# A change to a kernel

A Trainium2 kernel in raw Bass. Each change is traced through the code before it is run; then its result is given, and at the end why.

## The inputs

From the reference program:

~~~python
D_MODEL = 1024
BATCH = 1
SEQ = 256
DEPTH = 2
N_MIXERS = 2
N_HGRN_LAYERS = (DEPTH + 1) // 2
N_DSA_LAYERS = DEPTH // 2
HGRN_EXPAND = 128
HGRN_HEADS = D_MODEL // HGRN_EXPAND
HGRN_DK = HGRN_EXPAND
HGRN_DV = D_MODEL // HGRN_HEADS
HGRN_CHUNK = 32
ATT_HEADS = 16
ATT_HEAD_DIM = D_MODEL // ATT_HEADS
ATT_KV_HEADS = 2
ATT_GROUP = ATT_HEADS // ATT_KV_HEADS
IDX_HEADS = 8
IDX_HEAD_DIM = 64
TOPK_MAX = 256
Q_BLOCK = 128
DSA_SPLITS = (ATT_HEADS * ATT_HEAD_DIM, ATT_KV_HEADS * ATT_HEAD_DIM, ATT_KV_HEADS * ATT_HEAD_DIM,
              IDX_HEADS * IDX_HEAD_DIM, IDX_HEAD_DIM, IDX_HEADS)
DSA_IN_WIDTH = sum(DSA_SPLITS)
REL_BUCKETS = 32
REL_MAX_DIST = 128
D_FF = 2816
CONV_WIDTH = 3
EPS = 1e-6
NEG_BIG = -1e30
TINY = 1e-30
N_EVEN = (DEPTH + 1) // 2
N_ODD = DEPTH // 2
N_NORMS = 6
D_FF_2 = ((8 * D_MODEL // 3 + 127) // 128) * 128
FFN_RES = 0.5
SB_HEADS = 8
SB_HEAD_DIM = 64
SB_WIDTH = SB_HEADS * SB_HEAD_DIM
SB_BLOCK = 128
CONV_CH = D_MODEL // 2
def setup_inputs(seed=0):
    out = dict(first_inputs(seed))
    for name, value in second_inputs(seed + 1).items():
        if name != "x":
            out[name + "_2"] = value
    return out
def setup_inputs(seed=0):
    import zlib
    import numpy as np
    out = dict(_drawn_inputs(seed))
    spreads = {}
    factors = {'gla_b_gate_2': 8.0}
    for name, (base, spread) in spreads.items():
        noise = np.random.default_rng([zlib.crc32(name.encode()), seed]).standard_normal(out[name].shape)
        drawn = base * np.exp(spread * noise) if base else spread * noise
        out[name] = __import__('jax').numpy.asarray(drawn.astype(out[name].dtype))
    for name, factor in factors.items():
        out[name] = (out[name] * factor).astype(out[name].dtype)
    return out
~~~

## The kernel

This version passes the check below. Parts that the changes do not touch are left out, as marked.

~~~python
from contextlib import ExitStack
import math
import numpy as np
import concourse.bass as bass
from concourse import mybir
F32 = mybir.dt.float32
F32R = mybir.dt.float32r
BF16 = mybir.dt.bfloat16
U8 = mybir.dt.uint8
ALU = mybir.AluOpType
ACT = mybir.ActivationFunctionType
AX_X = mybir.AxisListType.X
P = 128
D = 1024
SEQ = 256
NTB = SEQ // P
NK = D // P
FF = 2816
SLAB = 256
NF = FF // SLAB
RING = 4
# ... lines 22 to 24 left out
TINY = 1e-30
LN_EDGE = 2.0 ** -60
HG_HEADS = 8
GLA_HEADS = 4
# ... lines 29 to 34 left out
GLA_TAU = 16.0
SOFTPLUS_EDGE = 20.0
CONV_CHUNKS = 4
# ... lines 38 to 44 stand in the diff
AT_BANKS = [0, 1, 6]
IDENT, CAUSAL, STRICT, TRI, ONES, ONEHOT, ZEROS = 0, 128, 256, 384, 512, 640, 1024
CONST_COLS = ZEROS + 512
# ... lines 48 to 68 left out
class Tally:
    def __init__(self):
        self.n = {}
    def __call__(self, sem, more=1):
        self.n[sem] = self.n.get(sem, 0) + more
        return self.n[sem]
class Uses:
    def __init__(self):
        self.uses = [0] * RING
        self.dmas = [0] * RING
    def take(self, slot, dmas=1):
        u = self.uses[slot]
        self.uses[slot] += 1
        self.dmas[slot] += 16 * dmas
        return u, self.dmas[slot]
    def skip(self, slot, n):
        self.uses[slot] += n
        self.dmas[slot] += 16 * n
def build(nc, A, out):
    with ExitStack() as ctx:
        def sb(name, shape, dt=F32):
            return ctx.enter_context(nc.sbuf_tensor(name, shape, dt))
        def sem(name):
            return ctx.enter_context(nc.semaphore(name))
        raw = [sb(f"raw{s}", [P, 2048]) for s in range(RING)]
        w_hi = [sb(f"w_hi{s}", [P, 2048], F32R) for s in range(RING)]
        w_lo = [sb(f"w_lo{s}", [P, 2048], F32R) for s in range(RING)]
# ... lines 96 to 98 left out
        xn = sb("xn", [P, NTB, D])
# ... lines 100 to 102 left out
        level_mask = sb("level_mask", [P, len(LEVELS), P], U8)
# ... lines 104 to 107 left out
        ps = ctx.enter_context(nc.psum_tensor("ps", [P, 8, 512], F32))
        bias_dram = nc.dram_tensor("bias_rows", (ATT_HEADS, P, DISTS), F32, kind="Internal").ap()
        ident = const[:, IDENT:IDENT + P]
        zeros = const[:, ZEROS:ZEROS + 512]
# ... lines 112 to 120 left out
        one_minus_lb = small[:, 80:88]
# ... lines 122 to 128 left out
        def words(a, n):
            return arena[:, a:a + n]
        proj = words(0, 16 * 512).rearrange("p (s n) -> p s n", n=512)
# ... lines 132 to 138 left out
        for name, src in [
            ("attn_norm", A["attn_norm"].rearrange("l (c p) -> (l c) p", p=P)),
            ("ffn_norm", A["ffn_norm"].rearrange("l (c p) -> (l c) p", p=P)),
            ("hgrn_gate_norm", A["hgrn_gate_norm"]),
            ("hgrn_lower_bounds", A["hgrn_lower_bounds"].rearrange("l (c p) -> (l c) p", p=P)),
            ("norm_g_2", A["norm_g_2"].rearrange("l g (c p) -> (l g c) p", p=P)),
# ... lines 145 to 152 left out
        ]:
            row_of[name] = n_rows
            done, n = 0, src.shape[0]
            while done < n:
                k = min(n - done, P - n_rows % P)
                row_src.append((n_rows % P, n_rows // P, k, src[done:done + k, :]))
                done += k
# ... lines 160 to 166 stand in the diff
        w_gate = words(14336, 512)
        def col(name, i=0):
            c = row_of[name] + i
            return cols[:, c:c + 1]
        raw_full = [sem(f"raw_full{s}") for s in range(RING)]
        hi_done = [sem(f"hi_done{s}") for s in range(RING)]
        slab_ready = [sem(f"slab_ready{s}") for s in range(RING)]
        slab_used = [sem(f"slab_used{s}") for s in range(RING)]
        x_in = [sem(f"x_in{tb}") for tb in range(NTB)]
        zeros_set, first_in, rows_in, tables_in = sem("zeros_set"), sem("first_in"), sem("rows_in"), sem("tables_in")
# ... lines 177 to 183 left out
        proj_free = [sem(f"proj_free{s}") for s in range(RING)]
        up_half = sem("up_half")
        half_done = sem("half_done")
        conv_in = [sem(f"conv_in{b}") for b in range(2)]
        tap_done = [sem(f"tap_done{b}") for b in range(2)]
        conv_done = [sem(f"conv_done{b}") for b in range(2)]
        silu_done = [sem(f"silu_done{b}") for b in range(2)]
        gt_done = [sem(f"gt_done{b}") for b in range(2)]
        gt_hi = [sem(f"gt_hi{b}") for b in range(2)]
# ... lines 193 to 204 stand in the diff
        sb_z, sb_min, sb_ln, sb_sp, sb_rest, sb_w, sb_pv = (
            sem("sb_z"), sem("sb_min"), sem("sb_ln"), sem("sb_sp"), sem("sb_rest"), sem("sb_w"), sem("sb_pv"))
        cv_tap, cv_turn, cv_ms, cv_std, cv_norm, cv_back, cv_silu = (
            sem("cv_tap"), sem("cv_turn"), sem("cv_ms"), sem("cv_std"), sem("cv_norm"), sem("cv_back"), sem("cv_silu"))
        stored = sem("stored")
        block = ctx.enter_context(nc.Block())
        def col_slab(w, c0, n=SLAB):
            return w[:, bass.ds(c0, n)].rearrange("(c p) n -> p c n", p=P)
        def row_slab(w, r0):
            return w[bass.ds(r0, SLAB), :].rearrange("(c p) n -> p c n", p=P)
        def raw_cols(s, a=0, n=SLAB):
            return raw[s][:, :].rearrange("p (c n) -> p c n", c=NK)[:, :, a:a + n]
# ... lines 217 to 222 left out
        hgrn_in, hgrn_out = A["hgrn_w_in"][0], A["hgrn_w_out"][0]
        dsa_in, dsa_out = A["dsa_w_in"][0], A["dsa_w_out"][0]
        hyb_in, hyb_out = A["hyb_w_in_2"][0], A["hyb_w_out_2"][0]
        gla_in, gla_out = A["gla_w_in_2"][0], A["gla_w_out_2"][0]
        DSA_K, DSA_V, DSA_QI, DSA_KI, DSA_W = 1024, 1152, 1280, 1792, 1856
# ... lines 228 to 241 stand in the diff
                q=words(0, 2048).rearrange("p (c t) -> p c t", t=SEQ), k=words(2048, 512).rearrange("p (c t) -> p c t", t=SEQ),
                qi=words(2560, 1024).rearrange("p (c t) -> p c t", t=SEQ), ki=words(3584, SEQ),
                v=words(3584 + SEQ, SEQ).rearrange("p (b n) -> p b n", b=NTB), w=words(4096, 16),
# ... lines 245 to 248 left out
                mask=words(6144, 512).rearrange("p (b s) -> p b s", b=2),
                a=words(6656, 1536).rearrange("p (b s) -> p b s", b=6), pt=words(15360, 1024).rearrange("p (b s) -> p b s", b=4))
        def hyb_views():
            return dict(
                q=words(0, 1024).rearrange("p (c t) -> p c t", t=SEQ), k_all=words(1024, 1024),
                k=words(1024, 1024).rearrange("p (c t) -> p c t", t=SEQ),
                gate=words(3072, 1024).rearrange("p (s c t) -> p s c t", s=2, t=SEQ),
# ... lines 256 to 259 left out
        def halves(t, m):
            v = t.rearrange("p (n two m) -> p n two m", two=2, m=m)
            return v[:, :, 0, :], v[:, :, 1, :]
# ... lines 263 to 266 left out
        def _(sp):
            ring = Uses()
            def load(slot, pieces):
                u, _ = ring.take(slot, len(pieces))
                sp.wait_ge(slab_ready[slot], u + 1)
                for dst, src in pieces:
                    sp.dma_start(dst, src).then_inc(raw_full[slot], 16)
            def load_four_columns(w, c0, n):
                with sp.Fori(0, n) as i:
                    for s in range(RING):
                        sp.wait_ge(slab_ready[s], i + (ring.uses[s] + 1))
                        sp.dma_start(raw_cols(s), col_slab(w, i * (RING * SLAB) + (c0 + s * SLAB))).then_inc(raw_full[s], 16)
                for s in range(RING):
                    ring.skip(s, n)
# ... lines 281 to 283 left out
            def load_ffn(f):
# ... lines 285 to 287 left out
                with sp.Fori(0, NF - 1) as i:
                    sp.wait_ge(slab_ready[0], i + (ring.uses[0] + 1))
                    sp.dma_start(raw_cols(0), col_slab(up, i * SLAB + SLAB)).then_inc(raw_full[0], 16)
                    sp.wait_ge(slab_ready[1], i + (ring.uses[1] + 1))
                    sp.dma_start(raw_cols(1), col_slab(up, i * SLAB + (FF + SLAB))).then_inc(raw_full[1], 16)
                    sp.wait_ge(slab_ready[2], i + (ring.uses[2] + 1))
                    sp.dma_start(raw_rows(2), row_slab(down, i * SLAB)).then_inc(raw_full[2], 16)
                for s in range(3):
                    ring.skip(s, NF - 1)
                load(3, [(raw_rows(3), row_slab(down, (NF - 1) * SLAB))])
# ... lines 298 to 310 stand in the diff
            load(0, [(raw_cols(0, 0, 64), ki), (raw_cols(0, 64, 64), ki), (raw_cols(0, P, P), col_slab(dsa_in, DSA_V, P))])
            load(1, [(raw_cols(1), col_slab(dsa_in, DSA_QI))])
            load(2, [(raw_cols(2), col_slab(dsa_in, DSA_QI + SLAB))])
# ... lines 314 to 337 left out
        def _(pool):
            ring = Uses()
# ... lines 340 to 343 left out
            def low_one(slot):
                u, _ = ring.take(slot)
                low(slot, u)
            def low_four(n):
                with pool.Fori(0, n) as i:
                    for s in range(RING):
                        low(s, i + ring.uses[s])
                for s in range(RING):
                    ring.skip(s, n)
            def low_ffn():
                low_one(0)
                low_one(1)
                with pool.Fori(0, NF - 1) as i:
                    low(2, i + ring.uses[2])
                for s in range(3):
# ... lines 359 to 372 stand in the diff
            pool.wait_ge(bias_in, 16)
            dsa = dsa_views()
            for tb in range(NTB):
# ... lines 376 to 378 left out
                for g in range(0, ATT_HEADS, 4):
                    S = (tb + 1) * P
                    dst = bias_x[:, g:g + 4, :] if tb else dsa["bias_0"][:, g:g + 4, :]
                    pool.tensor_tensor(dst, bias_x[:, g:g + 4, SEQ - S:SEQ],
                                       dsa["mask"][:, tb, 0:S].unsqueeze(1).broadcast_to([P, 4, S]), ALU.add).then_inc(at_bias, 1)
# ... lines 384 to 388 left out
            low_one(0)
            low_one(1)
            low_four(1)
# ... lines 392 to 398 stand in the diff
            ring, want = Uses(), Tally()
            products_done = 4
            made = [0] * RING
            def link(ins):
                ins.then_inc(act_step, 1)
                act.wait_ge(act_step, want(act_step))
            def high(slot, u, full):
                act.wait_ge(raw_full[slot], full)
                act.wait_ge(slab_used[slot], u + 1)
                act.activation(w_hi[slot][:, :], raw[slot][:, :], ACT.Copy).then_inc(hi_done[slot], 1)
            def high_one(slot, dmas=1):
                high(slot, *ring.take(slot, dmas))
            def high_four(n):
                with act.Fori(0, n) as i:
                    for s in range(RING):
                        high(s, i + ring.uses[s], i * 16 + (ring.dmas[s] + 16))
                for s in range(RING):
                    ring.skip(s, n)
            def all_copied():
                for s in range(RING):
                    act.wait_ge(proj_free[s], made[s] + 1)
            def evacuate(s, dst, scale=1.0, func=ACT.Copy):
                act.wait_ge(slab_used[s], ring.uses[s] + 1)
                ins = act.activation(dst, ps[:, 4 + s, :], func, scale=scale).then_inc(proj_free[s], 1)
                made[s] += 1
                return ins
# ... lines 425 to 438 left out
            def split_turned(gains):
                for c in range(NK):
                    if c % 2 == 0:
                        act.wait_ge(turned, want(turned))
                    act.activation(x_hi[:, c, :], ps[:, 4 + c // 2, c % 2 * SEQ:c % 2 * SEQ + SEQ], ACT.Copy,
                                   scale=gains[c]).then_inc(x_hi_done, 1)
# ... lines 445 to 461 left out
            def ffn(conv, f_conv, f):
# ... lines 463 to 485 left out
                def split(b, i, last):
# ... lines 487 to 489 left out
                    dst = x_hi if last else g_hi
# ... lines 491 to 515 left out
            p0, t, k, src = row_src[0]
            act.dma_start(rows[p0:p0 + k, t, :], src).then_inc(first_in, 16)
# ... lines 518 to 523 left out
            high_one(0)
            act.wait_ge(cols_ready, 1)
# ... lines 526 to 546 stand in the diff
                    act.activation(la["sq"][tb], ps[:, 2 * tb:2 * tb + 2, :].rearrange("p b n -> p (b n)"), ACT.Square)\
                        .then_inc(la_sq, 1)
# ... lines 549 to 558 stand in the diff
            act.wait_ge(bias_vec_done, 1)
            link(act.activation(bias_vec[0:ATT_HEADS, :], ps[0:ATT_HEADS, 2, 0:DISTS], ACT.Copy, scale=-1.0))
            act.dma_start(bias_dram, bias_vec[0:ATT_HEADS, :].unsqueeze(1).broadcast_to([ATT_HEADS, P, DISTS]))\
                .then_inc(bias_out, 16)
# ... lines 563 to 579 stand in the diff
            norm("ffn_norm", 0, 1)
            ffn(True, 0, 0)
# ... lines 582 to 609 left out
            def exps(n):
                S = (n // ATT_HEADS + 1) * P
# ... lines 612 to 633 left out
            for l in range(2):
# ... lines 635 to 698 left out
                else:
# ... lines 700 to 707 left out
                    ins.then_inc(gate_x, 1)
                    act.wait_ge(gate_x, 1)
# ... lines 710 to 717 stand in the diff
                rms_product()
                updates += 1
# ... lines 720 to 723 left out
                if l == 0:
                    high_one(0)
                    high_one(1)
                rms_product()
# ... lines 728 to 734 stand in the diff
            def link(ins):
                ins.then_inc(dve_step, 1)
                dve.wait_ge(dve_step, want(dve_step))
            def flat(bank, n=1):
                return ps[:, bank:bank + n, :].rearrange("p b n -> p (b n)")
            def copy_product(s, at, parts=(P, 512), scale=1.0):
                used[s] += 1
                made[s] += 1
                dve.wait_ge(slab_used[s], used[s] + 1)
                dst, src = arena[0:parts[0], at:at + parts[1]], ps[0:parts[0], 4 + s, 0:parts[1]]
                dve.tensor_scalar(dst, src, scale, None, ALU.mult).then_inc(proj_free[s], 1)
# ... lines 746 to 748 left out
            def copy_four(n, at):
                with dve.Fori(0, n) as i:
                    for s in range(RING):
                        dve.wait_ge(slab_used[s], i + (used[s] + 2))
                        dve.tensor_copy(arena[:, bass.ds(i * 2048 + (at + s * 512), 512)], ps[:, 4 + s, :]).then_inc(proj_free[s], 1)
                for s in range(RING):
                    used[s] += n
                    made[s] += n
# ... lines 757 to 794 left out
            def add_normed_product(half):
                dve.wait_ge(gain_in, want(gain_in, 16))
                for tb in range(NTB):
                    product_done(tb)
                    mean_square(tb)
                    dve.tensor_tensor(xn[:, tb, 0:512], flat(2 * tb), gain_row[:, 0:512], ALU.mult).then_inc(y_gained, 1)
                    r = inverse_root(tb, half)
                    dve.tensor_tensor(xn[:, tb, 512:1024], flat(2 * tb + 1), gain_row[:, 512:1024], ALU.mult).then_inc(y_gained, 1)
                    dve.wait_ge(y_gained, want(y_gained, 2))
                    dve.scalar_tensor_tensor(h[:, tb, :], xn[:, tb, :], r, h[:, tb, :], ALU.mult, ALU.add).then_inc(h_ready, 1)
# ... lines 805 to 810 stand in the diff
                    def low(slot):
                        dve.wait_ge(hi_done[slot], i + (used[slot] + 2))
                        dve.tensor_tensor(w_lo[slot][:, :], raw[slot][:, :], w_hi[slot][:, :].bitcast(F32), ALU.subtract)\
                            .then_inc(slab_ready[slot], 1)
                    if not last:
                        low(0)
                    if conv:
                        for b in range(2):
                            bank = ps[:, 4 + 2 * odd + b, :]
                            def tap(g, k):
                                shift = 2 - k
                                c = i * 2 + (row_of["ffn_conv_w"] + f_conv * 132 + k * 44 + g * 22 + b)
                                dst = ff_c[:, b, g, shift:SEQ]
# ... lines 824 to 847 left out
                body(NF - 1, 0, True)
                used[0] += NF
                used[1] += NF
# ... lines 851 to 910 stand in the diff
                    dve.wait_ge(la_sq, want(la_sq))
                    link(dve.tensor_reduce(head_ssq[:, a:z], la["sq"][tb].rearrange("p (h d) -> p h d", d=dv), AX_X, ALU.add))
                    dve.tensor_scalar(head_ms[:, a:z], head_ssq[:, a:z], 1.0 / dv, EPS, ALU.mult, ALU.add).then_inc(la_ms, 1)
# ... lines 914 to 930 left out
            for s in range(RING):
                dve.sem_inc(slab_ready[s], 1)
                dve.sem_inc(slab_used[s], 1)
                dve.sem_inc(proj_free[s], 1)
            for b in range(2):
                dve.sem_inc(gt_done[b], 1)
# ... lines 937 to 945 stand in the diff
            lb_col = cols[:, row_of["hgrn_lower_bounds"]:row_of["hgrn_lower_bounds"] + NK]
            dve.tensor_tensor(lb_a, lb_col, lb_col, ALU.subtract).then_inc(lb_step, 1)
            dve.wait_ge(lb_step, 2)
            link(dve.reciprocal(lb_a, lb_b))
# ... lines 950 to 972 stand in the diff
            ffn(True, 0, 0)
            add_product(norm_block)
# ... lines 975 to 985 left out
            for tb in range(NTB):
                S = (tb + 1) * P
                score = dsa["score"][:, tb, 0:S]
                for hd in range(IDX_HEADS):
                    w = dsa["w_scaled"][:, tb * IDX_HEADS + hd:tb * IDX_HEADS + hd + 1]
                    bank, at = (2 * (1 + hd // 4) + hd % 2, hd // 2 % 2) if tb else (hd % 2, hd // 2)
# ... lines 992 to 999 left out
            for tb in range(NTB):
                S = (tb + 1) * P
# ... lines 1002 to 1004 left out
                rest, src = dsa["rest"][:, 0:S], score
                for _ in range(TOP_K // 8):
                    link(dve.max(top8, src))
                    link(dve.match_replace(rest, top8, src, TAKEN))
                    src = rest
                mask = dsa["mask"][:, tb, 0:S]
# ... lines 1011 to 1014 left out
            def logits(n):
                tb, hd = divmod(n, ATT_HEADS)
                S = (tb + 1) * P
                slot = n % 6
# ... lines 1019 to 1025 left out
            def copy_turned(n):
                S = (n // ATT_HEADS + 1) * P
# ... lines 1028 to 1059 left out
            for l in range(2):
# ... lines 1061 to 1064 left out
                if l == 0:
# ... lines 1066 to 1085 left out
                    def convolve(n):
                        for _ in range(n):
# ... lines 1088 to 1090 left out
                            src, dst, w = hyb["pad"][:, c, k:k + SEQ], hyb["co"][:, c, :], col("conv_dw_w_2", k * 4 + c)
# ... lines 1092 to 1129 left out
                    for tb in range(NTB):
                        dve.tensor_scalar(xn[:, tb, 0:512], ps[:, 6 + tb, :], ln_mv[:, 2 * tb:2 * tb + 1], ln_rstd[:, tb:tb + 1],
                                          ALU.subtract, ALU.mult).then_inc(cv_norm, 1)
# ... lines 1133 to 1137 left out
                else:
                    la = gla_views()
# ... lines 1140 to 1157 stand in the diff
                norm("norm_g_2", l * 6 + 4)
                ffn(False, 0, 3 + 2 * l)
                add_normed_product(True)
        @block.tensor
        def _(pe):
            used, made, want = [0] * RING, [0] * RING, Tally()
# ... lines 1164 to 1187 left out
            def token_slab(s):
                return tokens(s, 4 + s, 0, SLAB, 0)
            def project_four(how, n, fresh=None):
                with pe.Fori(0, n) as i:
                    for s in range(RING):
                        pe.wait_ge(slab_ready[s], i + (used[s] + 2))
                        pe.wait_ge(proj_free[s], i + (made[s] + 1))
                        (how(s) if s or fresh is None else how(s, fresh)).then_inc(slab_used[s], 1)
                for s in range(RING):
                    used[s] += n
                    made[s] += n
# ... lines 1199 to 1206 left out
            def half_token_slab(s, tb):
                if tb == 0:
                    begin(s)
                ins = tokens(s, 4 + s, 0, SLAB, 0, [tb])
                if tb == NTB - 1:
                    ins.then_inc(slab_used[s], 1)
            def all_copied():
                for s in range(RING):
                    pe.wait_ge(proj_free[s], made[s] + 1)
# ... lines 1216 to 1251 left out
            def ffn(f):
# ... lines 1253 to 1266 left out
                def down(s, u, i, last):
# ... lines 1268 to 1277 left out
                    ins.then_inc(slab_used[s], 1)
                up(0, 0, True)
                with pe.Fori(0, NF // 2) as j:
                    for odd in range(2):
                        up(j * 2 + (odd + 1), 1 - odd)
                        i = j * 2 + odd
                        down(2, i + used[2], i, False)
                down(3, used[3], NF - 1, True)
                used[0] += NF
# ... lines 1287 to 1310 stand in the diff
                        o = ps[:, 2 * tb + c // 512, c % 512:c % 512 + dv]
                        n = 2 * hd + tb
                        if within:
                            ins = pe.matmul(o, la["scores"][:, n * P:n * P + P], v_of(la, tb, hd, dv),
                                            start=c % 512 == 0, stop=tb == 0,
                                            skip_group_check=True)
                        else:
# ... lines 1318 to 1331 stand in the diff
                pe.wait_ge(proj_free[3], made[3] + 1)
                keep_warm(WARM_HEADS)
# ... lines 1334 to 1346 left out
            turn_rows(n_rows)
            pe.wait_ge(tables_in, 3 * 16)
# ... lines 1349 to 1359 stand in the diff
            turn()
            ffn(0)
# ... lines 1362 to 1372 left out
            def index_dots(pair):
                tb = min(pair, 1)
                S = (tb + 1) * P
                per = 512 // S
# ... lines 1377 to 1386 left out
            copied = list(made)
# ... lines 1388 to 1399 left out
            def queries_keys(n):
                tb, hd = divmod(n, ATT_HEADS)
                S = (tb + 1) * P
# ... lines 1403 to 1443 left out
            for l in range(2):
# ... lines 1445 to 1449 left out
                if l == 0:
# ... lines 1451 to 1511 left out
                    for c in range(4):
                        for tb in range(NTB):
                            at = c % 2 * SEQ + tb * P
# ... lines 1515 to 1518 left out
                else:
                    la = gla_views()
                    pe.wait_ge(slab_ready[2], used[2] + 2)
                    features(2, 0, 0, GATE_RANK, 0, x_new()).then_inc(slab_used[2], 1)
# ... lines 1523 to 1526 left out
                    for c in range(4):
                        ins = pe.matmul(ps[:, 1 + c // 2, c % 2 * SEQ:c % 2 * SEQ + SEQ], w_gate[0:GATE_RANK, c * P:c * P + P],
                                        la["rank"], start=True, stop=True, skip_group_check=True)
                    ins.then_inc(gate_mm, 1)
# ... lines 1531 to 1541 stand in the diff
                keep_warm(WARM_NORMED)
                turn()
# ... lines 1544 to 1549 left out
def kernel(**inputs):
# ... lines 1551 to 1557 left out
    A = {name: nc.dram_tensor("in_" + name, a.shape, mybir.dt.from_np(a.dtype), kind="ExternalInput").ap()
# ... lines 1559 to 1563 left out
~~~

## The check

Each version is built for the chip and then run in the instruction-level simulator with its race detector on. The run must end, and the outputs must be finite and agree with the reference within bounds. A version can fail by a data race, a semaphore race, a deadlock, NaN or inf, wrong values, a read of memory that it has not written, or a refusal by the build. The simulator fills memory that was never written with NaN and refuses most reads of bytes that still belong to an earlier tile. The race detector takes semaphore waits and drains, with what follows from them, as order. Queue order serves between TensorE's matmuls and transposes, except in the row-tile case below; on another engine it does not order a compute instruction's write after an earlier compute instruction's read, whatever the distance. It also counts as data races, when nothing orders them, two engines on one PSUM bank and 32-partition quadrant, reads included; two matmuls from different row tiles of one tiling mode into one bank and quadrant; and two Pool instructions in which different Q7 cores both read or both write the same 16 partitions, the cores being counted from each operand's start partition. A wait on an engine's compute instruction covers its earlier compute instructions. Most reads of SBUF or PSUM bytes last written under another tensor's name are refused, padding included.

## Change 1, to the kernel above

~~~diff
--- before.py
+++ after.py
@@ -38,7 +38,7 @@
 TAPS_AHEAD, TAPS_BETWEEN = 64, 8
 BUCKETS = 32
 MAX_DIST = 128
-LEVELS = [64, 32, 16, 8, 4, 2, 1]
+LEVELS = [1, 2, 4, 8, 16, 32, 64]
 DISTS = 3 * P
 WARM_STEP, WARM_HEADS = 4, 3
 WARM, WARM_NORMED = 12, 18
@@ -160,7 +160,7 @@
                 n_rows += k
         n_row_tiles = -(-n_rows // P)
         n_first = row_src[0][2]
-        rows = words(8192, n_row_tiles * P).rearrange("p (t n) -> p t n", n=P)
+        rows = words(12288, n_row_tiles * P).rearrange("p (t n) -> p t n", n=P)
         masks_in = words(10240, len(LEVELS) * P).rearrange("p (l n) -> p l n", n=P)
         rel_bias_sb = words(15360, ATT_HEADS)
         bias_vec = words(15488, DISTS)
@@ -193,12 +193,11 @@
         g_ready = sem("g_ready")
         dve_step = sem("dve_step")
         act_step = sem("act_step")
-        la_gate, la_ln_in, la_ln, la_k = sem("la_gate"), sem("la_ln_in"), sem("la_ln"), sem("la_k")
-        la_diff, la_exp, la_factors, la_scores = sem("la_diff"), sem("la_exp"), sem("la_factors"), sem("la_scores")
+        la_k, la_decay, la_factors, la_scores = sem("la_k"), sem("la_decay"), sem("la_factors"), sem("la_scores")
         la_masked, la_cross = sem("la_masked"), sem("la_cross")
         la_out, la_sq, la_ms, la_std, la_silu = sem("la_out"), sem("la_sq"), sem("la_ms"), sem("la_std"), sem("la_silu")
-        la_q = sem("la_q")
         gate_rank, gate_mm, gate_x, gate_ln = sem("gate_rank"), sem("gate_mm"), sem("gate_x"), sem("gate_ln")
+        gate_log, gate_decay = sem("gate_log"), sem("gate_decay")
         ix_dots, ix_relu, ix_acc = sem("ix_dots"), sem("ix_relu"), sem("ix_acc")
         at_mask, at_bias, at_qk, at_max, at_exp, at_tr, at_pt, at_pv = (
             sem("at_mask"), sem("at_bias"), sem("at_qk"), sem("at_max"), sem("at_exp"), sem("at_tr"), sem("at_pt"), sem("at_pv"))
@@ -228,14 +227,13 @@
         def hgrn_views():
             return dict(
                 q=words(0, 2048), f=words(2048, 2048), v=proj[:, 8:12, :], gate=words(6144, 2048),
-                k=words(8192, 2048), b=words(10240, 2048), qt=words(12288, 2048), ln2=words(12288, 2048),
-                kt=xn[:, :, :].rearrange("p b n -> p (b n)"), scores=words(14336, 2048),
-                e=words(2048, 2048), cross=words(2048, 1024), sq=[words(10240, 1024), words(11264, 1024)])
+                k=words(8192, 2048), decay=words(10240, 2048), qt=words(12288, 2048), scores=words(14336, 2048),
+                cross=words(2048, 1024), sq=[words(10240, 1024), words(11264, 1024)])
         def gla_views():
             return dict(
                 q=words(0, 1024), k=words(1024, 1024), v=proj[:, 4:8, :], gate=words(4096, 2048),
-                x=words(6656, 1024), f=words(6656, 1024), b=words(8704, 1024), e=words(9728, 1024),
-                qt=words(10752, 1024), kt=xn[:, 0, :], scores=words(12800, 1024), cross=words(13824, 512),
+                x=words(6656, 1024), f=words(6656, 1024), decay=words(8704, 1024), e=words(9728, 1024),
+                qt=words(10752, 1024), scores=words(12800, 1024), cross=words(13824, 512),
                 sq=[words(6656, 1024), words(7680, 1024)], rank=proj[0:GATE_RANK, 12, 0:SEQ])
         def dsa_views():
             return dict(
@@ -298,13 +296,14 @@
             for tb in range(NTB):
                 sp.dma_start(h[:, tb, :], A["x"][0, tb * P:tb * P + P, :]).then_inc(x_in[tb], 16)
             for s in range(RING):
-                load(s, [(raw_cols(s), col_slab(hgrn_in, s * SLAB))])
+                load(s, [(raw_cols(s), col_slab(hgrn_in, D + s * SLAB))])
             for p0, t, k, src in row_src[1:]:
                 sp.dma_start(rows[p0:p0 + k, t, :], src).then_inc(rows_in, 16)
             sp.dma_start(const[:, CAUSAL:ZEROS], A["shape_const"][:, CAUSAL:ZEROS]).then_inc(tables_in, 16)
             sp.dma_start(masks_in, A["level_masks"]).then_inc(tables_in, 16)
             sp.dma_start(rel_bias_sb[0:BUCKETS, :], A["rel_bias"]).then_inc(tables_in, 16)
-            load_four_columns(hgrn_in, RING * SLAB, 3)
+            load_four_columns(hgrn_in, 0, 1)
+            load_four_columns(hgrn_in, 2 * D, 2)
             load_out(hgrn_out)
             load_ffn(0)
             ki = dsa_in[:, DSA_KI:DSA_KI + 64].rearrange("(c p) n -> p c n", p=P)
@@ -359,14 +358,12 @@
                     ring.skip(s, NF - 1)
                 low_one(3)
             pool.memset(zeros, 0.0).then_inc(zeros_set, 1)
-            pool.memset(xn[:, :, :], 0.0)
-            low_four(3)
-            pool.wait_ge(la_gate, 1)
-            for hd in range(HG_HEADS):
-                k = hgrn_views()["k"][:, hd * SEQ:hd * SEQ + SEQ]
-                ins = pool.tensor_scalar(k, k, one_minus_lb[:, hd:hd + 1], None, ALU.mult)
-            ins.then_inc(la_k, 1)
-            low_four(2)
+            ring.skip(0, 1)
+            for s in range(1, RING):
+                low_one(s)
+            low_four(1)
+            for s in range(RING):
+                ring.skip(s, 3)
             low_ffn()
             low_four(2)
             low_one(0)
@@ -392,7 +389,9 @@
             low_ffn()
             low_ffn()
             low_one(2)
-            low_four(4)
+            low_four(1)
+            for s in range(RING):
+                ring.skip(s, 3)
             low_ffn()
         @block.scalar
         def _(act):
@@ -526,21 +525,13 @@
             split_turned([col("attn_norm", c) for c in range(NK)])
             for s in range(1, RING):
                 high_one(s)
-            def linear_attention(H, slabs, last):
-                for n, m in enumerate(LEVELS + [P]):
-                    for half in halves(la["e"], m):
-                        act.wait_ge(la_diff, want(la_diff))
-                        act.activation(half, half, ACT.Exp).then_inc(la_exp, 1)
-                    if n in slabs:
-                        s, dst = slabs[n]
-                        evacuate(s, dst)
-                        high_one(s)
-                n = SLAB * 2 * (RING - len(last))
-                for s in range(RING - len(last)):
-                    act.wait_ge(proj_free[s], made[s] + 1)
-                act.activation(la["gate"][:, 0:n], la["gate"][:, 0:n], ACT.Silu)
-                for s in last:
+            def linear_attention(H):
+                for s in range(RING):
+                    evacuate(s, la["v"][:, s, :])
+                    high_one(s)
+                for s in range(RING):
                     evacuate(s, la["gate"][:, s * 512:s * 512 + 512], func=ACT.Silu)
+                    high_one(s)
                 preload_sqrt().then_inc(la_silu, 1)
                 for tb in range(NTB):
                     act.wait_ge(la_out, want(la_out))
@@ -549,10 +540,13 @@
                     act.wait_ge(la_ms, want(la_ms))
                     at = tb * H
                     act.activation(head_std[:, at:at + H], head_ms[:, at:at + H], ACT.Sqrt).then_inc(la_std, 1)
-                for s in last:
-                    high_one(s)
             la = hgrn_views()
-            high_four(1)
+            for s in range(RING):
+                high_one(s)
+                act.wait_ge(slab_used[s], ring.uses[s])
+                at = slice(s * 512, s * 512 + 512)
+                act.activation(la["k"][:, at], ps[:, 4 + s, :], ACT.Sigmoid, scale=-1.0)
+                act.activation(la["f"][:, at], ps[:, 4 + s, :], ACT.Sigmoid).then_inc(proj_free[s], 1)
             columns(n_first, n_rows, 2)
             act.wait_ge(lb_step, 1)
             act.activation(lb_b, lb_a, ACT.Exp).then_inc(lb_step, 1)
@@ -563,17 +557,7 @@
             high_four(1)
             for s in range(RING):
                 made[s] += 2
-            all_copied()
-            act.activation(la["k"], la["f"], ACT.Sigmoid, scale=-1.0)
-            act.activation(la["f"], la["f"], ACT.Sigmoid).then_inc(la_gate, 1)
-            for s in range(RING):
-                evacuate(s, proj[:, 8 + s, :])
-                high_one(s)
-                if s == 0:
-                    act.wait_ge(la_ln_in, 1)
-                    act.activation(la["f"], la["f"], ACT.Ln)
-                    act.activation(la["ln2"], la["ln2"], ACT.Ln, scale=1.0 / LN_EDGE).then_inc(la_ln, 1)
-            linear_attention(HG_HEADS, {2 * s + 2: (s, proj[:, 12 + s, :]) for s in range(3)}, [3])
+            linear_attention(HG_HEADS)
             split_turned([col("hgrn_gate_norm")] * NK)
             high_one(0)
             high_one(1)
@@ -710,8 +694,12 @@
                     link(act.activation(la["e"], la["x"], ACT.Abs))
                     link(act.activation(la["e"], la["e"], ACT.Exp, scale=-1.0))
                     act.activation(la["e"], la["e"], ACT.Ln, bias=1.0).then_inc(gate_ln, 1)
-                    high_four(1)
-                    linear_attention(GLA_HEADS, {j + 1: (j % RING, proj[:, 4 + j, :]) for j in range(6)}, [2, 3])
+                    high_one(0)
+                    act.wait_ge(gate_log, 1)
+                    act.activation(la["f"], la["x"], ACT.Exp, scale=1.0 / GLA_TAU).then_inc(gate_decay, 1)
+                    for s in range(1, RING):
+                        high_one(s)
+                    linear_attention(GLA_HEADS)
                     split_turned([col("gla_norm_g_2", c % 2) for c in range(NK)])
                 high_one(0)
                 high_one(1)
@@ -728,7 +716,7 @@
                 updates += 1
         @block.vector
         def _(dve):
-            used, made, want = [0] * RING, [0] * RING, Tally()
+            used, made, want, lows = [0] * RING, [0] * RING, Tally(), Uses()
             def all_copied():
                 for s in range(RING):
                     dve.wait_ge(proj_free[s], made[s] + 1)
@@ -805,6 +793,15 @@
             def out_used():
                 for s in range(RING):
                     used[s] += 1
+            def low_one(slot):
+                u, _ = lows.take(slot)
+                dve.wait_ge(hi_done[slot], u + 1)
+                dve.tensor_tensor(w_lo[slot][:, :], raw[slot][:, :], w_hi[slot][:, :].bitcast(F32), ALU.subtract)\
+                    .then_inc(slab_ready[slot], 1)
+            def lows_elsewhere(n):
+                for s in range(RING):
+                    lows.skip(s, n[s])
+            FFN_USES = [NF, NF, NF - 1, 1]
             def ffn(conv, f_conv, f):
                 q0 = f * NF
                 def body(i, odd, last):
@@ -851,60 +848,68 @@
                 used[2] += NF - 1
                 used[3] += 1
             def linear_attention(la, H, dv, gains):
-                q, k, qt, kt, b, e = la["q"], la["k"], la["qt"], la["kt"], la["b"], la["e"]
+                q, k, qt, f = la["q"], la["k"], la["qt"], la["f"]
                 scores = la["scores"]
-                banks = H // 2
-                def differences(n):
-                    m = levels[n]
-                    b_lo, b_up = halves(b, m)
-                    e_lo, e_up = halves(e, m)
-                    r = b_lo[:, :, m - 1:m].broadcast_to([P, H * SEQ // (2 * m), m])
-                    if n:
-                        dve.wait_ge(la_factors, want(la_factors, 2))
-                    for dst, x, y in ((e_lo, r, b_lo), (e_up, b_up, r)):
-                        dve.tensor_tensor(dst, x, y, ALU.subtract).then_inc(la_diff, 1)
+                W = H // 2 * SEQ
+                base = want(la_factors, 0)
+                def group(t, g):
+                    return t[:, g * W:g * W + W]
+                def decay(n, g):
+                    if n == 0:
+                        return group(f, g)
+                    at = sum(H * SEQ >> j for j in range(1, n)) + g * (W >> n)
+                    return la["decay"][:, at:at + (W >> n)]
                 def by_head(t, bank):
                     return t[:, bank * 512:bank * 512 + 512].rearrange("p (n t) -> p n t", t=P)
-                for hd in range(H):
-                    a = hd * SEQ
-                    ins = dve.tensor_tensor_scan(b[:, a:a + SEQ], la["f"][:, a:a + SEQ], zeros[:, 0:SEQ], 0.0, ALU.add, ALU.add)
-                link(ins)
-                levels = LEVELS + [P]
-                differences(0)
-                for n in range(banks):
+                def masked(n, g):
+                    m = LEVELS[n]
+                    mask = level_mask[:, n, :].rearrange("p (n two m) -> p n two m", two=2, m=m)[:, :, 1, :]
+                    mask = mask.unsqueeze(1).broadcast_to([P, H, P // (2 * m), m])
+                    at = scores[:, g * H * P:(g + 1) * H * P]\
+                        .rearrange("p (b n two m) -> p b n two m", b=H, two=2, m=m)[:, :, :, 1, :]
+                    src = ps[:, 2 * (n % 2) + g, 0:H * 64].rearrange("p (b n m) -> p b n m", b=H, m=m)
                     dve.wait_ge(la_scores, want(la_scores))
-                    ins = dve.tensor_tensor(by_head(scores, n), by_head(flat(n), 0),
-                                            ident.unsqueeze(1).broadcast_to([P, 4, P]), ALU.mult)
-                ins.then_inc(la_masked, 1)
-                def masked(n):
-                    m = levels[n]
-                    mask = level_mask[:, n, :].rearrange("p (n two m) -> p n two m", two=2, m=m)[:, :, 1, :]
-                    mask = mask.unsqueeze(1).broadcast_to([P, 8, P // (2 * m), m])
-                    dve.wait_ge(la_masked, want(la_masked))
-                    for bank in range(H // 4):
-                        dve.wait_ge(la_scores, want(la_scores))
-                        at = scores[:, bank * 1024:bank * 1024 + 1024]\
-                            .rearrange("p (b n two m) -> p b n two m", b=8, two=2, m=m)[:, :, :, 1, :]
-                        src = flat(2 * (n % 2) + bank).rearrange("p (b n m) -> p b n m", b=8, m=m)
-                        ins = dve.copy_predicated(at, mask, src)
-                    ins.then_inc(la_masked, 1)
-                for n, m in enumerate(levels):
-                    if 1 <= n < len(LEVELS):
-                        dve.wait_ge(la_scores, want(la_scores, 0) + H // 4)
-                    for t, x, part in ((kt, k, 0), (qt, q, 1)):
-                        dve.wait_ge(la_exp, want(la_exp))
-                        dve.tensor_tensor(halves(t, m)[part], halves(x, m)[part], halves(e, m)[part], ALU.mult)\
-                            .then_inc(la_factors, 1)
-                    if n < len(LEVELS):
-                        differences(n + 1)
-                        if n:
-                            masked(n - 1)
-                    if n == len(LEVELS) - 1:
-                        masked(n)
-                want(la_masked)
-                dve.wait_ge(la_factors, want(la_factors, 2))
+                    dve.copy_predicated(at, mask, src).then_inc(la_masked, 1)
+                def next_level(n, g):
+                    m = LEVELS[n]
+                    dve.wait_ge(la_factors, base + 2 * n + g + 1)
+                    if n:
+                        dve.wait_ge(la_decay, want(la_decay))
+                    pair = decay(n, g).rearrange("p (n two) -> p n two", two=2)
+                    lower, upper = pair[:, :, 0], pair[:, :, 1]
+                    if n < len(LEVELS) - 1:
+                        k_lo, q_up = halves(group(k, g), m)[0], halves(group(qt, g), m)[1]
+                        to = [P, W // (2 * m), m]
+                        by_lo, by_up = lower.unsqueeze(2).broadcast_to(to), upper.unsqueeze(2).broadcast_to(to)
+                    else:
+                        def block(t, tb, half):
+                            return group(t, g).rearrange("p (h b two m) -> p h b two m", b=NTB, two=2, m=m)[:, :, tb, half, :]
+                        def of_block(d, tb):
+                            return d.rearrange("p (h b) -> p h b", b=NTB)[:, :, tb].unsqueeze(2).broadcast_to([P, H // 2, m])
+                        k_lo, q_up = block(k, 0, 0), block(qt, 1, 1)
+                        by_lo, by_up = of_block(lower, 1), of_block(upper, 0)
+                    dve.tensor_tensor(q_up, q_up, by_lo, ALU.mult)
+                    dve.tensor_tensor(k_lo, k_lo, by_up, ALU.mult).then_inc(la_factors, 1)
+                    if n < len(LEVELS) - 1:
+                        dve.tensor_tensor(decay(n + 1, g), lower, upper, ALU.mult).then_inc(la_decay, 1)
+                for g in range(2):
+                    dve.tensor_tensor(group(qt, g), group(q, g), group(f, g), ALU.mult).then_inc(la_factors, 1)
+                low_one(3)
+                for n in range(H // 2):
+                    dve.wait_ge(la_scores, want(la_scores))
+                    dve.tensor_tensor(by_head(scores, n), by_head(flat(n), 0),
+                                      ident.unsqueeze(1).broadcast_to([P, 4, P]), ALU.mult).then_inc(la_masked, 1)
+                dve.wait_ge(la_masked, want(la_masked, H // 2))
+                for n in range(len(LEVELS)):
+                    for g in range(2):
+                        masked(n, g)
+                        next_level(n, g)
+                    low_one(n % RING)
+                want(la_factors, 2 + 2 * len(LEVELS))
+                want(la_masked, 2 * len(LEVELS))
                 dve.wait_ge(la_scores, want(la_scores, H // 4))
                 dve.tensor_copy(la["cross"][:, 0:H * P], flat(4, H // 4)).then_inc(la_cross, 1)
+                low_one(3)
                 gate = la["gate"].rearrange("p (s n) -> p s n", n=512)
                 for tb in range(NTB):
                     a, z = tb * H, tb * H + H
@@ -937,9 +942,10 @@
             dve.wait_ge(first_in, 2 * 16)
             for tb in range(NTB):
                 norm_block(tb)
+            low_one(0)
             dve.wait_ge(cols_ready, 1)
             split_normed("attn_norm", 0)
-            copy_four(1, 0)
+            lows_elsewhere([1, 2, 2, 2])
             dve.wait_ge(tables_in, 3 * 16)
             dve.wait_ge(cols_ready, 2)
             link(dve.tensor_copy(level_mask[:, :, :], masks_in))
@@ -950,23 +956,39 @@
             link(dve.tensor_tensor(lb_b, lb_b, lb_a, ALU.mult))
             link(dve.tensor_tensor(lb, lb_b, lb_b, ALU.subtract))
             link(dve.tensor_scalar(one_minus_lb, lb, -1.0, 1.0, ALU.mult, ALU.add))
-            copy_four(1, 2048)
+            la = hgrn_views()
             for s in range(RING):
-                used[s] += 2
-                made[s] += 2
-            la = hgrn_views()
-            dve.wait_ge(la_gate, 1)
+                used[s] += 1
+                made[s] += 1
+            all_copied()
             for hd in range(HG_HEADS):
                 f = la["f"][:, hd * SEQ:hd * SEQ + SEQ]
                 ins = dve.tensor_scalar(f, f, one_minus_lb[:, hd:hd + 1], lb[:, hd:hd + 1], ALU.mult, ALU.add)
             link(ins)
-            dve.tensor_scalar(la["ln2"], la["f"], TINY, LN_EDGE, ALU.max, ALU.min)
-            dve.tensor_scalar(la["f"], la["f"], LN_EDGE, None, ALU.max).then_inc(la_ln_in, 1)
-            dve.wait_ge(la_ln, 1)
-            dve.tensor_tensor(la["f"], la["f"], la["ln2"], ALU.add).then_inc(la_q, 1)
-            dve.wait_ge(la_q, 1)
+            link(dve.tensor_scalar(la["f"], la["f"], TINY, None, ALU.max))
+            for hd in range(HG_HEADS):
+                k = la["k"][:, hd * SEQ:hd * SEQ + SEQ]
+                ins = dve.tensor_scalar(k, k, one_minus_lb[:, hd:hd + 1], None, ALU.mult)
+            ins.then_inc(la_k, 1)
+            for s in range(RING):
+                copy_product(s, s * 512)
+                if s < RING - 1:
+                    low_one(s)
+            all_copied()
+            dve.wait_ge(la_k, 1)
+            for s in range(RING):
+                used[s] += 2
+                made[s] += 2
             dve.wait_ge(bias_out, 16)
             linear_attention(la, HG_HEADS, P, [col("hgrn_gate_norm")] * NK)
+            lows_elsewhere(FFN_USES)
+            lows_elsewhere([3, 3, 3, 3])
+            lows_elsewhere(FFN_USES)
+            lows_elsewhere(FFN_USES)
+            lows_elsewhere([4, 4, 3, 3])
+            lows_elsewhere(FFN_USES)
+            lows_elsewhere(FFN_USES)
+            lows_elsewhere([1, 1, 2, 1])
             out_used()
             add_product(norm_block)
             split_normed("ffn_norm", 0)
@@ -1140,18 +1162,20 @@
                     used[2] += 1
                     dve.wait_ge(slab_used[2], used[2] + 1)
                     dve.tensor_copy(la["rank"], ps[0:GATE_RANK, 0, 0:SEQ]).then_inc(gate_rank, 1)
-                    for s in range(2):
-                        copy_product(s, s * 512, scale=P ** -0.5)
+                    copy_product(0, 0, scale=P ** -0.5)
+                    low_one(0)
+                    copy_product(1, 512, scale=P ** -0.5)
                     dve.wait_ge(gate_ln, 1)
-                    link(dve.scalar_tensor_tensor(la["x"], la["x"], 0.0, la["e"], ALU.min, ALU.subtract))
-                    link(dve.tensor_scalar(la["x"], la["x"], 1.0 / GLA_TAU, None, ALU.mult))
-                    for s in range(2, RING):
-                        copy_product(s, s * 512)
+                    dve.scalar_tensor_tensor(la["x"], la["x"], 0.0, la["e"], ALU.min, ALU.subtract).then_inc(gate_log, 1)
+                    low_one(1)
+                    copy_product(2, 2 * 512)
+                    low_one(2)
+                    copy_product(3, 3 * 512)
                     all_copied()
+                    dve.wait_ge(gate_decay, 1)
                     for s in range(RING):
                         used[s] += 2
                         made[s] += 2
-                    dve.sem_inc(la_q, 1)
                     linear_attention(la, GLA_HEADS, SLAB, [col("gla_norm_g_2", c % 2) for c in range(NK)])
                 out_used()
                 add_normed_product(False)
@@ -1287,24 +1311,34 @@
                 used[1] += NF
                 used[2] += NF - 1
                 used[3] += 1
-            def linear_attention(la, H, dv, between):
-                def scores(per, n, bank, k, q):
-                    out_ap = ps[:, bank + n // per, n % per * (512 // per):(n % per + 1) * (512 // per)]
-                    if len(q.shape) == 3:
-                        out_ap = out_ap.rearrange("p (n m) -> p n m", m=q.shape[2])
-                    ins = pe.matmul(out_ap, k, q, start=True, stop=True, skip_group_check=True)
-                    if n % per == per - 1:
+            def linear_attention(la, H, dv):
+                copied = list(made)
+                rest = [(s, tb) for s in (0, 1, 2, 3) * 2 for tb in range(NTB)]
+                def between():
+                    half_token_slab(*rest.pop(0))
+                def full_scores(n, bank, k, q):
+                    ins = pe.matmul(ps[:, bank + n // 4, n % 4 * P:n % 4 * P + P], k, q, start=True, stop=True, skip_group_check=True)
+                    if n % 4 == 3:
                         ins.then_inc(la_scores, 1)
-                masked = want(la_masked, 0)
+                between()
+                between()
+                for s in range(RING):
+                    pe.wait_ge(proj_free[s], copied[s] + 1)
+                pe.wait_ge(la_k, 1)
                 for n in range(2 * H):
-                    scores(4, n, 0, la["k"][:, n * P:n * P + P], la["q"][:, n * P:n * P + P])
+                    full_scores(n, 0, la["k"][:, n * P:n * P + P], la["q"][:, n * P:n * P + P])
+                factors, masked = want(la_factors, 0), want(la_masked, 0)
                 for n, m in enumerate(LEVELS):
-                    between(n)
-                    pe.wait_ge(la_factors, want(la_factors, 2))
-                    pe.wait_ge(la_masked, masked + max(n, 1))
-                    for i in range(2 * H):
-                        scores(8, i, 2 * (n % 2), la["kt"][:, i * P:i * P + P], halves(la["qt"][:, i * P:i * P + P], m)[1])
-                between(len(LEVELS))
+                    for g in range(2):
+                        between()
+                        pe.wait_ge(la_factors, factors + 2 * n + g + 1)
+                        pe.wait_ge(la_masked, masked + H // 2 + max(2 * (n - 2) + g + 1, 0))
+                        for i in range(H):
+                            at = (g * H + i) * P
+                            q_up = halves(la["qt"][:, at:at + P], m)[1]
+                            ins = pe.matmul(ps[:, 2 * (n % 2) + g, i * 64:i * 64 + 64].rearrange("p (n m) -> p n m", m=m),
+                                            la["k"][:, at:at + P], q_up, start=True, stop=True, skip_group_check=True)
+                        ins.then_inc(la_scores, 1)
                 def outputs(tb, within):
                     for hd in range(H):
                         c = hd * dv
@@ -1318,14 +1352,14 @@
                             ins = pe.matmul(o, la["cross"][:, hd * P:hd * P + P], v_of(la, 0, hd, dv), start=False, stop=True,
                                             skip_group_check=True)
                     return ins
-                pe.wait_ge(la_masked, want(la_masked, 1 + len(LEVELS)))
+                pe.wait_ge(la_masked, want(la_masked, H // 2 + 2 * len(LEVELS)))
                 outputs(0, True).then_inc(la_out, 1)
                 for s in range(H // 4):
                     pe.wait_ge(proj_free[s], made[s] + 1)
-                pe.wait_ge(la_factors, want(la_factors, 2))
+                pe.wait_ge(la_factors, want(la_factors, 2 + 2 * len(LEVELS)))
                 for hd in range(H):
                     a = hd * SEQ
-                    scores(4, hd, 4, la["kt"][:, a:a + P], la["qt"][:, a + P:a + SEQ])
+                    full_scores(hd, 4, la["k"][:, a:a + P], la["qt"][:, a + P:a + SEQ])
                 outputs(1, True)
                 pe.wait_ge(la_cross, want(la_cross))
                 outputs(1, False).then_inc(la_out, 1)
@@ -1349,11 +1383,8 @@
             pe.matmul(ps[0:ATT_HEADS, 2, 0:DISTS], rel_bias_sb[0:BUCKETS, :], const[0:BUCKETS, ONEHOT:ONEHOT + DISTS],
                       start=True, stop=True).then_inc(bias_vec_done, 1)
             project_four(feature_slab, 1)
-            project_four(token_slab, 1)
             la = hgrn_views()
-            pe.wait_ge(la_q, 1)
-            pe.wait_ge(la_k, 1)
-            linear_attention(la, HG_HEADS, P, lambda n: half_token_slab(n // 2, n % 2))
+            linear_attention(la, HG_HEADS, P)
             turn(xn)
             project_out(x_new())
             keep_warm(WARM)
@@ -1531,11 +1562,7 @@
                     for s in range(1, RING):
                         project(feature_slab, s)
                     pe.wait_ge(gate_x, 1)
-                    pe.wait_ge(la_q, 2)
-                    def values_and_gates(n):
-                        for tb in range(NTB):
-                            half_token_slab(n % RING, tb)
-                    linear_attention(la, GLA_HEADS, SLAB, values_and_gates)
+                    linear_attention(la, GLA_HEADS, SLAB)
                     turn(xn)
                     fresh = x_new()
                 project_out(fresh if l else None)
~~~

### Trace

1. Hunks in order.
- LEVELS is reversed to 1..64. `rows` moves to word 12288.
- Semaphores la_gate, la_ln_in, la_ln, la_diff, la_exp and la_q go; la_decay, gate_log and gate_decay come.
- The hgrn and gla views drop b and kt (hgrn also ln2 and e) and gain `decay`.
- SP loads the f columns first, then q, then v and gate.
- Pool loses the xn memset, the k scaling and three lows per slot in both attention layers.
- ACT takes sigmoids straight from PSUM and evacuates v, then gate.
- DVE gains `lows`/`low_one`, and linear_attention multiplies decays instead of using log, scan and exp.
- PE computes level scores per group g in bank 2*(n%2)+g and pops 16 half slabs.

2. Arena. Does the move of `rows` collide? Hgrn k is 8192..10240 and ACT now writes it early, so `rows` had to leave. Its new place lies in qt (12288..14336). DVE writes qt only after `cols_ready` 2, by when the rows have been turned. `masks_in` (10240) lies under `decay`; level_mask is copied under `link` before that. bias_vec lies under scores and is closed by `dve.wait_ge(bias_out, 16)`.

3. Slab counts for HGRN, per slot: u0 f, u1 q, u2 v, u3 gate, u4 out.
- Lows: DVE takes slot 0 of u0, Pool slots 1..3, Pool all of u1, then skips 3, giving 5 each. DVE `lows_elsewhere([1,2,2,2])` gives [2,2,2,2]. Then come low_one 0,1,2 and 3 (u2), levels 0..3 (u3), levels 4..6 slots 0,1,2 (u4), and a final 3 (u4). All reach 5.
- ACT highs: u0, the loop u1, `high_four` u2, then two in linear_attention, giving 5. `evacuate` of v waits slab_used ≥ 3+1 = 4 (sem_inc plus u0..u2), and gate waits 5. Both are right.
- DVE: used is 1 for f, 2 at copy_product (waits 3), plus 2, plus out_used, giving 5.
- PE: first four, project_four, then 16 halves for 8 slabs.

4. Counts at GLA. FFN_USES [11,11,10,1] equals Pool's low_ffn. The elsewhere list is F0, DSA 3 each, F1, F2, hybrid [4,4,3,3], F3, F4, then rank plus q/k [1,1,2,1]. Some of Pool's lows are left out, but the visible ones fit this list. Pool then does low_four(1) and skips 3. DVE does 0,1,2,3, seven levels and 3, which is 12 lows. This matches.

5. Deadlock, HGRN. PE's first two halves need slot 0 u2, which DVE lows after copy_product(0). That needs ACT's high_four, which needs q consumed; project_four precedes it. PE level 0 uses slot 1, level 1 slot 2, level 2 slot 3, all low before DVE's first masked call. Level 3 takes slot 0 u3, low after DVE level 0; its high follows ACT's v(0) evacuation, fed by the first halves. DVE level 3 lows slot 3 u3, whose v halves PE ran at level 2. DVE level 4 lows slot 0 u4, after gate 0 evacuates, from PE level 3. Level 6 needs slot 2 from PE level 5. The last low_one(3) needs gate 3, from PE level 6, and the ACT high it waits for comes before ACT's la_out wait. No cycle.

6. Deadlock, GLA. DVE low_one(0) waits on ACT's high_one(0), which follows the Ln and needs nothing of DVE's after gate_rank. Then gate_log releases ACT's Exp and highs 1..3, which low_one(1) and (2) need. gate_decay is waited on after the copies. It closes.

7. Factors. DVE increments 2 at first, then next_level(n,g) makes 2+2n+g+1. PE level n,g waits 2n+g+1: n=0,g=0 gives 1; n=3,g=1 gives 8, made by next_level(2,1); n=6,g=1 gives 14. The final wait is 16. next_level's own wait base+2n+g+1 is its predecessor in that group. la_decay has 12 increments and 12 waits, in matching order.

8. Does next_level overwrite k or qt while PE reads them? It follows masked(n,g), whose la_scores wait is met by that group's last matmul; the initial full scores were waited on too. Group 1 is untouched by group 0's writes.

9. PSUM. Diagonal reads cover banks 0..3 (H=8) or 0..1 (H=4). Level 0 waits masked+H/2. Level 2,g waits one more per masked(0,g); level 3,g=0 waits +3, which is masked(1,0). Level 6,g=1 waits +10, masked(4,1). Outputs wait for all 14. Cross scores in banks 4,5 wait proj_free of slots 0,1. Is bank 2 still read by ACT for bias_vec when full scores start? PE's slab_ready for slot 0 u2 comes after hi_done from ACT's high_four, later in ACT than that linked read. The Trainium skill's PSUM page calls for guarding by bank and quadrant, and these waits do.

10. la_scores: H/2 + 14 + H/4 on both sides.

11. Successive copy_predicated calls overlap in scores. masked(n,g) waits on a matmul that waited on next_level(n-1,g), a later DVE instruction than masked(n-1,g). Ordered.

12. Does ACT's Square into sq hit `decay` in use? PE's la_out for tb 0 waits only la_masked, and next_level(6,1) follows masked(6,1). decay(6) sits at 10240+1984 = 12224..12256, inside sq[1] and not sq[0]. sq[1] is written only after the second la_out, behind the la_factors wait of 16. sq[0] overlaps level 1's decay, long consumed. For GLA, sq[0] overlaps f, read last at level 0, and sq[1] is clear of `decay` (8704..9728).

13. Reads of v: PE's begin for the gate slabs presumably waits proj_free as the other projections do (its body is left out). `cross` over f (2048) follows all reads of f, through the la_decay waits.

14. Arithmetic. Level 0 (m=1) pairs q1·f1 with k0. This is the decay from block start and to block end. At m=64 only block 0's lower k and block 1's upper q change, which is what cross needs. The diagonal uses raw q·k. Decay size for n=6, H=8 is 16 words per group, 8 pairs, as (h 4, b 2). Shapes agree: src is H·64 = (H, 64/m, m). TINY keeps f positive, and underflow gives finite zeros.

15. The removed xn memset served kt only; no read of unwritten xn appears. `level_masks` is built on unseen lines; whether it follows LEVELS cannot be read here.

16. New operands: ACT reads PSUM and writes SBUF; DVE inputs all start at partition 0; copy_predicated keeps three free dims. All legal.

17. Weighing: no fault was found. The riskiest new access is ACT's sq write near `decay`, closed by the offset 12224 and `pe.wait_ge(la_factors, want(la_factors, 2 + 2 * len(LEVELS)))`. The remaining risk is in unseen helpers. The forecast is a pass.

Verdict before the run: it passes the check (chance of passing: 83 in 100).

### Result

The version failed with a data race.

~~~text
RaceCondition: Single-core race (core 0)
READ(raw0) without proper synchronization with prior op WRITE(raw0) that updates raw_full0 to 1200, but this READ only waited on raw_full0 >= 1184. The prior op is SDMA packets on HWDGE queue of SP (qSPDynamicHW) engines 0,1,2,3,4,5,6,7,8,9,10,11,12,13,14,15 (#243 on engine 0).
Prior Instruction I-423 :  SP DMACopy out=[dt.float32@raw0_set:[[2048, 128], [256, 8], [1, 256]], R64[SP_bcreg0_lo:SP_bcreg0_hi]] in=[dt.float32@in_gla_w_in_2_set:R[SP_tmp_421][[3088, 128], [395264, 8], [1, 256]], R64[SP_bcreg0_lo:SP_bcreg0_hi]] queue=qSPDynamicHW mode=Copy oob_is_err=True cce_op=AluOpType.bypass single_packet=False ant_dge_precooked=True  update:S[raw_full0]+=16
Current Instruction I-4200 : DVE TensorTensor wait:S[hi_done0]>=69 out=[dt.float32r@w_lo0_set:[[2048, 128], [1, 2048]]] in=[dt.float32@raw0_set:[[2048, 128], [1, 2048]], dt.float32@w_hi0_set:[[2048, 128], [1, 2048]]] op=AluOpType.subtract  update:S[slab_ready0]++1
~~~

## Trying a fix

The READ is `low_one(0)` in DVE's GLA branch. It waits for `hi_done0` 69, whose ACT copy had waited for `raw_full0` 1184, while the WRITE from `in_gla_w_in_2` already takes `raw_full0` to 1200. So DVE counts one slot-0 use too few: 5+11+3+11+11+4+11+11+1 = 68 before it, where 69 passed. `lows_elsewhere([3, 3, 3, 3])`, added for DSA, is short. Pool's printed `low_four(2)` and `low_one(0)` make nine slabs, likely all inputs: q four, qi two, ki with v, k, and the weights w. The output product likely adds one per slot, giving [4, 3, 3, 3]. The repair has to supply that use before GLA; the DSA entry is where it belongs. The FFN, hybrid and rank entries recount as written.

~~~diff
--- before.py
+++ after.py
@@ -983,5 +983,5 @@
             linear_attention(la, HG_HEADS, P, [col("hgrn_gate_norm")] * NK)
             lows_elsewhere(FFN_USES)
-            lows_elsewhere([3, 3, 3, 3])
+            lows_elsewhere([4, 3, 3, 3])
             lows_elsewhere(FFN_USES)
             lows_elsewhere(FFN_USES)
~~~

Slot 0's first GLA low now waits for `hi_done0` 70, behind the copy that waits for 1200, and its next two for 71 and 72, matching v, gate and output weights. Nothing else reads `lows`, so no address or other semaphore moves. An overcount would deadlock. The DSA split rests partly on left-out lines, and a miscount in slots 1 to 3 or a later GLA fault could still appear. A pass is likelier. Chance of passing: 83 in 100.

The patched version passed the check.

The run confirms that one more slot-0 use at the DSA entry closes the race and that the check then finds nothing else; it was not run on a chip. The patch cures the fault: the wait now names the right copy. It gives up nothing of the change. The try guessed at left-out lines for the split into nine inputs and four output slabs, and for its recount of the hybrid entry; the run tests only the totals.

## Why change 1 failed

A wait on a completion count orders a read only if the count reaches at least the use being read. `lows` knows nothing of Pool's calls or of DVE's own `low` in `ffn`, so at each `low_one` the `lows_elsewhere` entries so far must add up, per slot, to the uses before it that are lowered outside DVE's `low_one`; the rule comes from `dve.wait_ge(hi_done[slot], u + 1)`. Before the change, Pool made these lows itself in `low_four(4)`, from a `ring` that each of its own calls had advanced.

A count one short also leaves the read unordered after ACT's new write of `w_hi0`, and lets DVE raise `slab_ready0` early. The Trainium skill's DMA page adds that only the full increment means the data has landed, so a chip can be harmed too: likely wrong `w_lo`, not run.

The trace in hindsight. Step 4 went wrong. It read the list as "DSA 3 each" and said "the visible ones fit this list", without adding it up per slot. The context of the Pool hunk prints `low_four(2)` followed by `low_one(0)`. Slots 1 to 3 need one use beyond `low_four(2)` to reach 3; that use is likely the output slab, on left-out lines, which slot 0 would have too, as `out_used` adds one for every slot.

Step 6 then took it that `low_one(0)` waits for this slab's `high_one(0)`, without computing the value it waits for. Step 17's "no fault was found" rests on both. Step 1 was also loose in saying that Pool loses three lows per slot in both attention layers: in HGRN slot 0 falls from five lows to one, so it loses four, which did not cause the failure. The counts in steps 3, 7, 10 and 12 hold when redone.

To carry over. When a change moves per-slot work to another engine and hard-codes skip lists, sum each list per slot from all the calls that the new count does not see, the other engine's unpaired `low_one` calls included, and compute the first wait value after the skips.
